# A change to a kernel

A Trainium2 kernel in raw Bass. Each change is traced through the code before it is run; then its result is given, and at the end why.

## The inputs

From the reference program:

~~~python
D_MODEL = 2048
BATCH = 1
SEQ = 1024
DEPTH = 1
DEC_BATCH = 8
DEC_SEQ = 8
PAST_LEN = 1024
PAGE_SIZE = 128
HEAD_DIM = 128
DIL_PAIRS = ((128, 1), (512, 4), (2048, 16))
N_GROUPS_A = len(DIL_PAIRS)
HEADS_PER_GROUP_A = 4
N_QH_A = N_GROUPS_A * HEADS_PER_GROUP_A
N_KVH_A = HEADS_PER_GROUP_A
WIDTH_A = HEADS_PER_GROUP_A * HEAD_DIM
WINDOW_MAX = 2048
N_QH_B = 8
N_KVH_B = 2
WIDTH_B = N_QH_B * HEAD_DIM
N_IDX_HEADS = 4
IDX_DIM = 64
TOPK_MAX = 256
BLOCK = 128
ROPE_THETA = 10000.0
EPS = 1e-6
SPLIT_SIZES = (N_QH_A * HEAD_DIM, N_KVH_A * HEAD_DIM, N_KVH_A * HEAD_DIM, WIDTH_A,
               N_QH_B * HEAD_DIM, N_KVH_B * HEAD_DIM, N_KVH_B * HEAD_DIM, WIDTH_B,
               N_IDX_HEADS * IDX_DIM, IDX_DIM, N_IDX_HEADS, D_MODEL, D_MODEL)
D_IN = sum(SPLIT_SIZES)
kernel_name = 'hybrid_dilated_dsa_gated_decode_step'
_drawn_inputs = setup_inputs
def setup_inputs(seed: int = 0) -> dict:
    key = jax.random.key(seed)
    ks = jax.random.split(key, 20)
    n_pages = PAST_LEN // PAGE_SIZE
    n_pool = (5 * DEC_BATCH * n_pages + 3) // 4
    win_buf = min(WINDOW_MAX, PAST_LEN)
    def nrm(k, shape, s=1.0):
        return s * jax.random.normal(k, shape, jnp.float32)
    page_table = jax.random.permutation(ks[7], n_pool)[: DEC_BATCH * n_pages].reshape(DEC_BATCH, n_pages).astype(jnp.int32)
    return {
        'x_prompt': nrm(ks[0], (BATCH, SEQ, D_MODEL)),
        'x_sample': nrm(ks[1], (DEC_BATCH, DEC_SEQ, D_MODEL)),
        'cache_win_k': nrm(ks[2], (DEPTH, DEC_BATCH, win_buf, N_KVH_A, HEAD_DIM)),
        'cache_win_v': nrm(ks[3], (DEPTH, DEC_BATCH, win_buf, N_KVH_A, HEAD_DIM)),
        'cache_k': nrm(ks[4], (DEPTH, n_pool, PAGE_SIZE, N_KVH_B, HEAD_DIM)),
        'cache_v': nrm(ks[5], (DEPTH, n_pool, PAGE_SIZE, N_KVH_B, HEAD_DIM)),
        'cache_idx_k': nrm(ks[6], (DEPTH, n_pool, PAGE_SIZE, IDX_DIM)),
        'page_table': page_table,
        'c_prompt': nrm(ks[8], (BATCH, D_MODEL)),
        'c_sample': nrm(ks[9], (DEC_BATCH, D_MODEL)),
        'g_norm': 1.0 + nrm(ks[10], (DEPTH, D_MODEL), 0.02),
        'w_ada': nrm(ks[11], (DEPTH, D_MODEL, 3 * D_MODEL), D_MODEL ** -0.5),
        'b_ada': nrm(ks[12], (DEPTH, 3 * D_MODEL), 0.02),
        'w_in': nrm(ks[13], (DEPTH, D_MODEL, D_IN), D_MODEL ** -0.5),
        'w_pa': nrm(ks[14], (DEPTH, WIDTH_A, D_MODEL), WIDTH_A ** -0.5),
        'w_pb': nrm(ks[15], (DEPTH, WIDTH_B, D_MODEL), WIDTH_B ** -0.5),
        'w_out': nrm(ks[16], (DEPTH, D_MODEL, D_MODEL), D_MODEL ** -0.5),
        'g_final': 1.0 + nrm(ks[17], (D_MODEL,), 0.02),
    }
def setup_inputs(seed=0):
    import zlib
    import numpy as np
    out = dict(_drawn_inputs(seed))
    spreads = {}
    factors = {'g_norm': 3.166, 'g_final': 2.826}
    for name, (base, spread) in spreads.items():
        noise = np.random.default_rng([zlib.crc32(name.encode()), seed]).standard_normal(out[name].shape)
        drawn = base * np.exp(spread * noise) if base else spread * noise
        out[name] = __import__('jax').numpy.asarray(drawn.astype(out[name].dtype))
    for name, factor in factors.items():
        out[name] = (out[name] * factor).astype(out[name].dtype)
    return out
~~~

## The kernel

This version passes the check below. Parts that the changes do not touch are left out, as marked.

~~~python
from contextlib import ExitStack
import numpy as np
import concourse.bass as bass
from concourse import mybir
F32 = mybir.dt.float32
F32R = mybir.dt.float32r
BF16 = mybir.dt.bfloat16
I32 = mybir.dt.int32
ALU = mybir.AluOpType
ACT = mybir.ActivationFunctionType
AX = mybir.AxisListType.X
P = 128
# ... lines 13 to 24 left out
HA, HB, KVB, GRP = 4, 8, 2, 3
# ... lines 26 to 44 left out
def shape_tables():
# ... lines 46 to 86 left out
    same = (np.arange(96)[:, None] % 32 == np.arange(P)[None] % 32)
    t["same"] = same.astype(np.float32)
# ... lines 89 to 92 left out
def decode_step(nc, ins, outs, scr):
    ctx = ExitStack()
    with ctx:
# ... lines 96 to 100 left out
        banks = ctx.enter_context(nc.psum_tensor("banks", [P, 8, 512], F32))
# ... lines 102 to 237 left out
        def leave_act(act, t, par, earlier, func):
            need(act, col_stored[par], 16 * earlier)
# ... lines 240 to 243 left out
        def leave_rotated(dve, t, par, earlier, rotated, half, rows=P, plain=0, between=None):
            need(dve, col_stored[par], 16 * earlier)
# ... lines 246 to 287 left out
        mask_b = at("mask_b", [P, 15 * P], BF16, A0 + 122368)
        keep_f = at("keep_f", [P, SEQ], F32, A0 + 126208)
        keep_b = at("keep_b", [P, 2, SEQ], BF16, A0 + 130304)
        mx = at("mx", [P, 96], F32, A0 + 134400)
        nmx = at("nmx", [P, 96], F32, A0 + 134784)
        lsum = at("lsum", [P, 96], F32, A0 + 135168)
        rinv = at("rinv", [P, 96], F32, A0 + 135552)
        v_t = at("v_t", [P, HA + KVB, TOK], F32, A0 + 135936)
        kiT = at("kiT", [ID, TOK], F32, A0 + 162048)
        k_tok = at("k_tok", [P, TT, VW], F32, A0 + 166400)
        ki_tok = at("ki_tok", [P, TT, ID], F32, A0 + 194048)
        mask_f = at("mask_f", [P, 15 * P], F32, A0 + 196352)
        kv_landed = sem("kv_landed")
        kv_turned = sem("kv_turned")
        kv_act = sem("kv_act")
        kv_dve = sem("kv_dve")
        kv_stored = sem("kv_stored")
        mask_cast = sem("mask_cast")
        q_landed = [sem(f"q_landed{i}") for i in range(2)]
        keep_landed = sem("keep_landed")
        keep_cast = sem("keep_cast")
        s_done = sem("s_done")
        mx_set = sem("mx_set")
        nmx_set = sem("nmx_set")
        exp_done = sem("exp_done")
        groups_added = sem("groups_added")
        rinv_set = sem("rinv_set")
        t_done = sem("t_done")
        t_out = sem("t_out")
        pv_done = sem("pv_done")
        o_out = sem("o_out")
        o_t_set = sem("o_t_set")
        att_stored = [sem(f"att_stored{i}") for i in range(2)]
        JOBS = []
        for i in range(QT):
            for a in range(HA):
                JOBS += [("A", i, a), ("B", i, 2 * a), ("B", i, 2 * a + 1)]
        NJ = len(JOBS)
        PER = HA + HB
        blocks_of = lambda n: JOBS[n][1] + 1
        SEG = lambda i: ((2, i + 1, 0), (1, min(5, i + 1), 8), (0, min(2, i + 1), 13))
        width_of = lambda n: (sum(s[1] for s in SEG(JOBS[n][1])) if JOBS[n][0] == "A" else JOBS[n][1] + 1) * P
        s_bank = lambda n: 0 if JOBS[n][0] == "A" else 4
        exps_before = lambda n, kind: max([m + 1 for m in range(n) if JOBS[m][0] == kind], default=0)
        a_jobs = lambda n: sum(JOBS[m][0] == "A" for m in range(n))
        T_BANK, O_BANK = 6, 7
        USES = []
        for n in range(NJ + 4):
            if 1 <= n <= NJ:
                USES.append(("w", n - 1, 0))
                if blocks_of(n - 1) > 4:
                    USES.append(("w", n - 1, 1))
            if n >= 3 and (n - 3) % PER == PER - 1:
                USES += [("o", (n - 3) // PER, g) for g in range(3)]
        use_no = {u: x for x, u in enumerate(USES)}
        def flat(bank, rows, width):
            return banks[0:rows, bank:bank + (width + 511) // 512, :].rearrange("p b n -> p (b n)")[:, 0:width]
        def sp_attention(sp):
            sp.wait_ge(chunk_done, 3 * N_PROJ)
            sp.wait_ge(col_stored[0], 16 * ((N_PROJ + 1) // 2))
            sp.wait_ge(col_stored[1], 16 * (N_PROJ // 2))
            sp.wait_ge(mask_stored, 16 * len(PICKS))
            proj = scr["proj"]
            tiles = lambda t, n: proj[t:t + n].rearrange("m p n -> p m n")
            sp.dma_start(k_t[:, 0:HA, :], tiles(T_KA, HA)).then_inc(kv_landed, 16)
            sp.dma_start(v_t[:, 0:HA, :], tiles(T_VA, HA)).then_inc(kv_landed, 16)
            sp.dma_start(k_t[:, HA:, :], tiles(T_KB, KVB)).then_inc(kv_landed, 16)
            sp.dma_start(v_t[:, HA:, :], tiles(T_VB, KVB)).then_inc(kv_landed, 16)
            sp.dma_start(kiT[:], proj[2, 0:ID, :]).then_inc(kv_landed, 16)
            sp.dma_start(mask_f[:], ins["mask_p"]).then_inc(kv_landed, 16)
            def store_outputs(i):
                sp.wait_ge(t_out, use_no["o", i, 2] + 1)
                sp.dma_start(scr["att"][:, :, i * P:(i + 1) * P].rearrange("m p n -> p m n"), o_t[:, i % 2])\
                    .then_inc(att_stored[i % 2], 16)
            for i in range(QT):
                need(sp, s_done, PER * (i - 1))
                for dst, first, n in ((0, T_QA, GRP * HA), (GRP * HA, T_QB, HB)):
                    sp.dma_start(q_tile[:, i % 2, dst:dst + n, :],
                                 proj[first:first + n, :, i * P:(i + 1) * P].rearrange("m p n -> p m n"))\
                        .then_inc(q_landed[i % 2], 16)
# ... lines 368 to 376 stand in the diff
            store_outputs(QT - 2)
            store_outputs(QT - 1)
            sp_sample(sp)
        def act_attention(act):
            for t in range(TT):
                rows = ROWS_OF(t)
                act.wait_ge(kv_turned, t + 1)
                b0 = 4 * (t % 2)
                nc.scalar.copy(k_tok[0:rows, t, 0:HA * HD], banks[0:rows, b0, :]).then_inc(kv_act, 1)
                nc.scalar.copy(v_tok[0:rows, t, 0:HA * HD], banks[0:rows, b0 + 1, :]).then_inc(kv_act, 1)
            act.wait_ge(kv_act, 2 * TT)
            act.wait_ge(kv_dve, 3 * TT)
            for src, cols, big, small in ((k_tok, (0, 512), "win_k_prompt", "win_k_sample"),
                                          (v_tok, (0, 512), "win_v_prompt", "win_v_sample"),
                                          (k_tok, (512, 768), "k_prompt", "k_sample"),
                                          (v_tok, (512, 768), "v_prompt", "v_sample"),
                                          (ki_tok, (0, ID), "idx_k_prompt", "idx_k_sample")):
                a, b = cols
                act.dma_start(flat_rows(outs[big]).rearrange("(t p) n -> p t n", p=P), src[:, 0:QT, a:b])\
                    .then_inc(kv_stored, 16)
                act.dma_start(flat_rows(outs[small]), src[0:SMP, QT, a:b]).then_inc(kv_stored, 16)
            for n in range(NJ + 4):
                if n < NJ:
                    act.wait_ge(nmx_set, n + 1)
                    need(act, t_done, 0 if n < 2 else last_use(n - 2) + 1)
                    nc.scalar.activation(p_buf[:, n % 2, 0:width_of(n)], flat(s_bank(n), P, width_of(n)), ACT.Exp,
                                         bias=nmx[:, n:n + 1], scale=SCALE, accum_out=lsum[:, n:n + 1])\
                        .then_inc(exp_done, 1)
                if ("w", n - 1, 1) in use_no:
                    x = use_no["w", n - 1, 1]
                    act.wait_ge(t_done, x + 1)
                    nc.scalar.copy(p_t[:, (n - 1) % 2, 512:blocks_of(n - 1) * P],
                                   banks[:, T_BANK, 0:(blocks_of(n - 1) - 4) * P]).then_inc(t_out, 1)
            act_sample(act)
        def last_use(n):
            return use_no["w", n, 1] if blocks_of(n) > 4 else use_no["w", n, 0]
        def flat_rows(ap):
            return ap.rearrange("l b t n -> (l b t) n" if len(ap.shape) == 4 else "l b t h d -> (l b t) (h d)")
        def pool_attention(pool):
            def cast_keep(i):
                pool.wait_ge(keep_landed, 16 * (i - 1))
                need(pool, s_done, PER * (i - 1))
                nc.gpsimd.tensor_copy(keep_b[:, i % 2, 0:(i + 1) * P], keep_f[:, 0:(i + 1) * P]).then_inc(keep_cast, 1)
            pool.wait_ge(kv_landed, 6 * 16)
            nc.gpsimd.tensor_copy(mask_b[:], mask_f[:]).then_inc(mask_cast, 1)
            for n in range(NJ):
# ... lines 423 to 429 stand in the diff
                    off = (i + 1) * P
                    for seg in SEG(i)[1:]:
                        w = seg[1] * P
                        dst = p_buf[:, n % 2, (i + 1) * P - w:(i + 1) * P]
                        nc.gpsimd.tensor_tensor(dst, dst, p_buf[:, n % 2, off:off + w], ALU.add)\
                            .then_inc(groups_added, 1)
                        off += w
                        pool.wait_ge(groups_added, 2 * a_jobs(n) + seg_no(seg))
            pool_sample(pool)
        def seg_no(seg):
            return 2 - seg[0]
        def dve_attention(dve):
            for t in range(TT):
                rows = ROWS_OF(t)
                dve.wait_ge(kv_turned, t + 1)
                b0 = 4 * (t % 2) + 2
                nc.vector.tensor_copy(k_tok[0:rows, t, 512:768], banks[0:rows, b0, 0:256]).then_inc(kv_dve, 1)
                nc.vector.tensor_copy(v_tok[0:rows, t, 512:768], banks[0:rows, b0, 256:512]).then_inc(kv_dve, 1)
                nc.vector.tensor_copy(ki_tok[0:rows, t, :], banks[0:rows, b0 + 1, 0:ID]).then_inc(kv_dve, 1)
            for n in range(NJ + 4):
                if n < NJ:
                    dve.wait_ge(s_done, n + 1)
                    nc.vector.tensor_reduce(mx[:, n:n + 1], flat(s_bank(n), P, width_of(n)), AX, ALU.max)\
                        .then_inc(mx_set, 1)
                    dve.wait_ge(mx_set, n + 1)
                    nc.vector.tensor_scalar(nmx[:, n:n + 1], mx[:, n:n + 1], -SCALE, None, ALU.mult).then_inc(nmx_set, 1)
                m = n - 1
                if 0 <= m < NJ:
                    dve.wait_ge(t_done, use_no["w", m, 0] + 1)
                    need(dve, pv_done, m - 1)
                    w = min(4, blocks_of(m)) * P
                    nc.vector.tensor_copy(p_t[:, m % 2, 0:w], banks[:, T_BANK, 0:w]).then_inc(t_out, 1)
                    dve.wait_ge(exp_done, m + 1)
                    nc.vector.reciprocal(rinv[:, m:m + 1], lsum[:, m:m + 1]).then_inc(rinv_set, 1)
                m = n - 2
                if 0 <= m < NJ:
                    kind, i, h = JOBS[m]
                    dve.wait_ge(pv_done, m + 1)
                    dve.wait_ge(rinv_set, m + 1)
                    need(dve, t_done, 0 if i < 2 else use_no["o", i - 2, 2] + 1)
                    c0 = (h if kind == "A" else HA + h) * HD
                    nc.vector.tensor_scalar(o_tok[:, i % 2, c0:c0 + HD], banks[:, O_BANK, 0:HD], rinv[:, m:m + 1],
                                            None, ALU.mult).then_inc(o_out, 1)
                if n >= 3 and (n - 3) % PER == PER - 1:
                    i = (n - 3) // PER
                    need(dve, att_stored[i % 2], 16 * (i // 2))
                    for g in range(3):
                        dve.wait_ge(t_done, use_no["o", i, g] + 1)
                        nc.vector.tensor_copy(o_t[:, i % 2, 4 * g:4 * g + 4, :],
                                              banks[:, T_BANK, :].rearrange("p (m n) -> p m n", m=4)).then_inc(t_out, 1)
            dve_sample(dve)
        def pe_attention(pe):
            pe.wait_ge(kv_landed, 6 * 16)
            pe.wait_ge(chunk_free, 3 * N_PROJ)
            for t in range(TT):
                rows = ROWS_OF(t)
                if t >= 2:
                    pe.wait_ge(kv_act, 2 * (t - 1))
                    pe.wait_ge(kv_dve, 3 * (t - 1))
                b0 = 4 * (t % 2)
                for bank, src, h0, n, c0 in ((0, k_t, 0, HA, 0), (1, v_t, 0, HA, 0), (2, k_t, HA, KVB, 0),
                                             (2, v_t, HA, KVB, 256)):
                    for h in range(n):
                        nc.tensor.transpose(banks[0:rows, b0 + bank, c0 + h * P:c0 + (h + 1) * P],
                                            src[:, h0 + h, t * P:t * P + rows], ident[:])
                nc.tensor.transpose(banks[0:rows, b0 + 3, 0:ID], kiT[:, t * P:t * P + rows], ident[0:ID, 0:ID])\
                    .then_inc(kv_turned, 1)
            pe.wait_ge(kv_act, 2 * TT)
            pe.wait_ge(kv_dve, 3 * TT)
            pe.wait_ge(mask_cast, 1)
            def pieces(start, width):
                a = start
                while a < start + width:
                    b = min(start + width, (a // 512 + 1) * 512)
                    yield a, b
                    a = b
            def scores(n):
                kind, i, h = JOBS[n]
                if n % PER == 0:
                    pe.wait_ge(q_landed[i % 2], 32 * (i // 2 + 1))
# ... lines 510 to 552 left out
            for n in range(NJ + 4):
# ... lines 554 to 561 left out
                if n >= 3 and (n - 3) % PER == PER - 1:
                    i = (n - 3) // PER
                    pe.wait_ge(o_out, PER * (i + 1))
# ... lines 565 to 586 left out
        same = at("same", [96, P], F32, H0 + 60544)
# ... lines 588 to 599 left out
        row_s = at("row_s", [P, 16], F32, V0 + 12416)
        MXA, MXB, MX3, MXC, NMA, NMB, LA, LB, RA, RB = 0, 1, 2, 5, 6, 7, 8, 9, 10, 11
# ... lines 602 to 606 left out
        st_out = [sem(f"st_out{i}") for i in range(2)]
# ... lines 608 to 615 left out
        la_sum = sem("la_sum")
        pva_done = sem("pva_done")
        o_row_set = sem("o_row_set")
        ra_set = sem("ra_set")
# ... lines 620 to 623 left out
        KU, SU = 12, 18
# ... lines 625 to 642 left out
        def sp_sample_early(sp):
# ... lines 644 to 652 left out
            sp.dma_start(same[:], ins["same"]).then_inc(smp_landed, 16)
# ... lines 654 to 657 left out
        def sp_sample(sp):
# ... lines 659 to 665 left out
            sp.wait_ge(st_out[0], NB * SU // 2)
            sp.wait_ge(st_out[1], NB * SU // 2)
# ... lines 668 to 689 left out
                                      rep_b[:, bass.ds(b, 1), :].rearrange("p o n -> p (o n)")).then_inc(prep_set, 1)
            prepare(0, 0, 0, False)
            prepare(1, 1, 0, False)
            with pool.Fori(1, NB // 2) as i:
                prepare(2 * i, 0, i, False)
                prepare(2 * i + 1, 1, i, False)
            pool_merge(pool)
        def key_group(j):
            return j // 2, j % 2
        def act_sample(act):
            def keys_out(base):
                for j in range(1, KU, 2):
                    h, half = key_group(j)
                    act.wait_ge(st_done, base + j + 1)
                    nc.scalar.copy(kp_t[:, h, half * 512:(half + 1) * 512], banks[:, 7, :]).then_inc(st_out[1], 1)
            keys_out(0)
            def body(b, par, half, last):
                act.wait_ge(nma_set, b + 1)
                if not isinstance(b, int) or b >= 1:
                    act.wait_ge(so_done, b)
                nc.scalar.activation(pa_s[:], flat(0, 96, NK), ACT.Exp, bias=row_s[0:96, NMA:NMA + 1], scale=SCALE,
                                     accum_out=row_s[0:96, LA:LA + 1]).then_inc(ea_done, 1)
                act.wait_ge(nmb_set, b + 1)
                nc.scalar.activation(pb_s[:], flat(3, SMP, NK), ACT.Exp, bias=row_s[0:SMP, NMB:NMB + 1], scale=SCALE,
                                     accum_out=row_s[0:SMP, LB:LB + 1]).then_inc(eb_done, 1)
                base = b * SU + KU
                if not last:
                    keys_out(base)
                else:
                    base = base - KU
                act.wait_ge(st_done, base + KU + 3)
                nc.scalar.copy(pb_t[:, 0:PAGES, :], banks[:, 6, :].rearrange("p (c r) -> p c r", c=PAGES))\
                    .then_inc(st_out[0], 1)
                act.wait_ge(st_done, base + KU + 4)
                nc.scalar.copy(pb_t[0:SMP, PAGES, :], banks[0:SMP, 7, 0:SMP]).then_inc(st_out[1], 1)
            each_sequence(act, body)
            act_merge(act)
        def dve_sample(dve):
            def keys_out(base):
                for j in range(0, KU, 2):
                    h, half = key_group(j)
                    dve.wait_ge(st_done, base + j + 1)
                    nc.vector.tensor_copy(kp_t[:, h, half * 512:(half + 1) * 512], banks[:, 6, :])\
                        .then_inc(st_out[0], 1)
            keys_out(0)
            def outputs_out(b, use):
                dve.wait_ge(st_done, use + 1)
                for h in range(HA):
                    last_i = nc.vector.tensor_copy(o_s[:, h, bass.ds(b * NT, NT)],
                                                   banks[:, 6, h * (32 + NT):h * (32 + NT) + NT])
                last_i.then_inc(st_out[0], 1)
                dve.wait_ge(st_done, use + 2)
                nc.vector.tensor_copy(o_s[:, HA:, bass.ds(b * NT, NT)],
                                      banks[:, 7, 0:SMP].rearrange("p (m n) -> p m n", n=NT)).then_inc(st_out[1], 1)
            def body(b, par, half, last):
                col1 = lambda c, r0=0, r1=96: row_s[r0:r1, c:c + 1]
                def link(ins_, sem_, per, k):
                    ins_.then_inc(sem_, 1)
                    dve.wait_ge(sem_, b * per + k)
                dve.wait_ge(sa_done, b + 1)
                link(nc.vector.tensor_reduce(col1(MXA), flat(0, 96, NK), AX, ALU.max), sa_step, 3, 1)
                for g in range(GRP):
                    last_i = nc.vector.tensor_copy(row_s[0:32, MX3 + g:MX3 + g + 1], col1(MXA, 32 * g, 32 * g + 32))
                link(last_i, sa_step, 3, 2)
                link(nc.vector.tensor_reduce(row_s[0:32, MXC:MXC + 1], row_s[0:32, MX3:MX3 + GRP], AX, ALU.max),
                     sa_step, 3, 3)
                for g in range(GRP):
                    last_i = nc.vector.tensor_scalar(col1(NMA, 32 * g, 32 * g + 32), row_s[0:32, MXC:MXC + 1], -SCALE,
                                                     None, ALU.mult)
                last_i.then_inc(nma_set, 1)
                dve.wait_ge(sb_done, b + 1)
                link(nc.vector.tensor_reduce(col1(MXB, 0, SMP), flat(3, SMP, NK), AX, ALU.max), sb_step, 1, 1)
                nc.vector.tensor_scalar(col1(NMB, 0, SMP), col1(MXB, 0, SMP), -SCALE, None, ALU.mult)\
                    .then_inc(nmb_set, 1)
                base = b * SU + KU
                if not isinstance(b, int) or b >= 1:
                    outputs_out(b - 1, base - 2)
                if not last:
                    keys_out(base)
                else:
                    base = base - KU
                dve.wait_ge(eb_done, b + 1)
                nc.vector.reciprocal(col1(RB, 0, SMP), col1(LB, 0, SMP)).then_inc(rb_set, 1)
                dve.wait_ge(la_sum, b + 1)
                nc.vector.reciprocal(col1(RA, 0, P), banks[:, 2, 256:257]).then_inc(ra_set, 1)
                by_group = lambda rows, bank, a, c: banks[0:rows, bank, a:a + 96 * c].rearrange(
                    "p (c g r) -> p c r g", c=c, g=GRP)
                dve.wait_ge(st_done, base + KU + 1)
                nc.vector.tensor_reduce(pa_t[:, 0:5, :], by_group(P, 6, 0, 5), AX, ALU.add).then_inc(st_out[0], 1)
                dve.wait_ge(st_done, base + KU + 2)
                nc.vector.tensor_reduce(pa_t[:, 5:8, :], by_group(P, 7, 0, 3), AX, ALU.add)
                nc.vector.tensor_reduce(pa_t[0:SMP, 8:9, :], by_group(SMP, 7, 288, 1), AX, ALU.add)\
                    .then_inc(st_out[1], 1)
                dve.wait_ge(ra_set, b + 1)
                dve.wait_ge(pva_done, b + 1)
                nc.vector.tensor_scalar(oa_row[:], banks[:, 1, 0:HD], col1(RA, 0, P), None, ALU.mult)\
                    .then_inc(o_row_set, 1)
                dve.wait_ge(rb_set, b + 1)
                dve.wait_ge(so_done, b + 1)
                nc.vector.tensor_scalar(ob_row[:], banks[0:SMP, 3, 0:HD], col1(RB, 0, SMP), None, ALU.mult)\
                    .then_inc(o_row_set, 1)
            each_sequence(dve, body)
            outputs_out(NB - 1, NB * SU - 2)
            dve_merge(dve)
        def pe_sample(pe):
            def turn_keys(base, earlier, par):
                for j in range(KU):
                    h, half = key_group(j)
                    if not isinstance(earlier, int) or earlier + j // 2 > 0:
                        pe.wait_ge(st_out[j % 2], earlier + j // 2)
                    src = win_k[par] if h < HA else pool_k[par]
                    c0 = (h if h < HA else h - HA) * HD
                    for q in range(4):
                        tr = nc.tensor.transpose(banks[:, 6 + j % 2, q * P:(q + 1) * P],
                                                 src[:, 4 * half + q, c0:c0 + HD], ident[:])
                    tr.then_inc(st_done, 1)
            pe.wait_ge(t_out, len(USES))
            pe.wait_ge(raw_landed[0], RAW)
            turn_keys(0, 0, 0)
            def turn_outputs():
                nc.tensor.transpose(banks[:, 6, 0:P], oa_row[:], ident[:]).then_inc(st_done, 1)
                nc.tensor.transpose(banks[:, 7, 0:SMP], ob_row[:], ident[0:SMP, 0:SMP]).then_inc(st_done, 1)
            def strips():
                return (0, 512, 0), (512, 1024, 1), (1024, NK, 2)
            def body(b, par, half, last):
                pe.wait_ge(prep_set, 7 * b + 7)
                earlier = b * (SU // 2) + KU // 2
                first = isinstance(b, int) and b == 0
                for x in range(2):
                    pe.wait_ge(st_out[x], earlier - (not first))
                if not isinstance(b, int) or b >= 1:
                    pe.wait_ge(o_row_set, b * 2)
                for a, z, bank in strips():
                    dst = banks[0:96, bank, 0:z - a]
                    for h in range(HA):
                        keys = kp_t[:, h, a:z] if a < PAST else k_t[:, h, SEQ:TOK]
                        nc.tensor.matmul(dst, qa_pad[:, par, h, :], keys, start=(h == 0), stop=False)
                    mask = mask_sb[:, a:z] if a < PAST else maskn[:, par, :]
                    mm = nc.tensor.matmul(dst, identb[0:96, 0:96], mask, start=False, stop=True)
                mm.then_inc(sa_done, 1)
                for a, z, bank in strips():
                    for kv in range(KVB):
                        keys = kp_t[:, HA + kv, a:z] if a < PAST else k_t[:, HA + kv, SEQ:TOK]
                        nc.tensor.matmul(banks[32 * kv:32 * kv + 32, 3 + bank, 0:z - a],
                                         qb_own[:, par, 4 * kv:4 * kv + 4, :].rearrange("p h t -> p (h t)"), keys,
                                         start=True, stop=False, skip_group_check=True)
                    mm = nc.tensor.matmul(banks[0:SMP, 3 + bank, 0:z - a], rep_own[:, par, :], keep_sb[:, a:z],
                                          start=False, stop=True, skip_group_check=True)
                mm.then_inc(sb_done, 1)
                if not first:
                    turn_outputs()
                if not last:
                    pe.wait_ge(raw_landed[1 - par], (half + (1 + par)) * RAW)
                    turn_keys(b * SU + KU, earlier, 1 - par)
                    used = KU // 2
# ... lines 845 to 852 stand in the diff
                        n = min(P, NK - c * P)
                        tr = nc.tensor.transpose(banks[0:n, 6 + x, (c - tiles[0]) * 96:(c - tiles[0] + 1) * 96],
# ... lines 855 to 862 stand in the diff
                                                 pb_s[:, c * P:c * P + n], ident[0:SMP, 0:SMP])
                    tr.then_inc(st_done, 1)
                for h in range(HA):
                    for c in range(PAGES + 1):
                        v = win_v[par][:, c, h * HD:(h + 1) * HD] if c < PAGES else v_tok[0:SMP, QT, h * HD:(h + 1) * HD]
                        w = pa_t[0:P if c < PAGES else SMP, c, :]
                        mm = nc.tensor.matmul(banks[32 * h:32 * h + 32, 1, 0:HD], w, v, start=(c == 0),
                                              stop=(c == PAGES), skip_group_check=True)
                mm.then_inc(pva_done, 1)
                for x in range(2):
                    pe.wait_ge(st_out[x], earlier + used + 2)
                for kv in range(KVB):
                    c0 = (HA + kv) * HD
                    for c in range(PAGES + 1):
                        v = pool_v[par][:, c, kv * HD:(kv + 1) * HD] if c < PAGES else v_tok[0:SMP, QT, c0:c0 + HD]
                        w = pb_t[0:P if c < PAGES else SMP, c, kv * 32:(kv + 1) * 32]
                        mm = nc.tensor.matmul(banks[32 * kv:32 * kv + 32, 3, 0:HD], w, v, start=(c == 0),
                                              stop=(c == PAGES), skip_group_check=True)
                mm.then_inc(so_done, 1)
            each_sequence(pe, body)
            pe.wait_ge(o_row_set, 2 * NB)
            for x in range(2):
                pe.wait_ge(st_out[x], NB * SU // 2 - 1)
            turn_outputs()
            pe_merge(pe)
        KA, KB_ = HA, HB
        KO = KA + KB_
        o_hi = at("o_hi", [P, KO, TOK], F32R, A0)
        o_lo = at("o_lo", [P, KO, TOK], F32R, A0 + 52224)
        o_in = at("o_in", [P, 2, TOK], F32, A0 + 104448)
        z_in = at("z_in", [P, 2, TOK], F32, A0 + 113152)
        og = at("og", [P, 2, TOK], F32, A0 + 121856)
        ua_g = at("ua_g", [P, 2, 384], F32, A0 + 130560)
        ub_g = at("ub_g", [P, 2, 384], F32, A0 + 133632)
        gates = at("gates", [P, 2, 2, TOK], F32, W0 + 40960)
        merged = at("merged", [P, 2, TOK], F32, W0 + 58368)
        m_in = at("m_in", [P, 4, TOK], F32, W0 + 40960)
        x_col = at("x_col", [P, 2, TT, P], F32, W0 + 40960)
        r_col = at("r_col", [P, 2, TOK], F32, W0 + 50176)
        r_tok = at("r_tok", [P, 2, TT, P], F32, W0 + 58880)
        sq_sum = at("sq_sum", [P, KT, TT], F32, W0 + 68096)
        y_row = at("y_row", [P, TT, D], F32, A0)
        g_row = at("g_row", [P, D], F32, A0 + TT * D * 4)
        oz_landed = [sem(f"oz_landed{i}") for i in range(2)]
        og_set = sem("og_set")
        o_hi_set = sem("o_hi_set")
        o_lo_set = sem("o_lo_set")
        u_landed = sem("u_landed")
        u_hi_set = sem("u_hi_set")
        u_lo_set = sem("u_lo_set")
        gate_landed = [sem(f"gate_landed{i}") for i in range(2)]
        u_done = sem("u_done")
        u_out = sem("u_out")
        m_set = sem("m_set")
        m_stored = [sem(f"m_stored{i}") for i in range(2)]
        m_landed = [sem(f"m_landed{i}") for i in range(4)]
        m_hi_set = sem("m_hi_set")
        m_lo_set = sem("m_lo_set")
        v_landed = sem("v_landed")
        v_hi_set = sem("v_hi_set")
        v_lo_set = sem("v_lo_set")
        y_done = sem("y_done")
        y_out = sem("y_out")
        r_set = sem("r_set")
        r_turned = sem("r_turned")
        r_stored = [sem(f"r_stored{i}") for i in range(2)]
        x_col_landed = [sem(f"x_col_landed{i}") for i in range(2)]
        r_added = sem("r_added")
        r_squared = sem("r_squared")
        r_summed = sem("r_summed")
        row_landed = [sem(f"row_landed{i}") for i in range(TT)]
        g_landed = sem("g_landed")
        y_ssum = sem("y_ssum")
        y_root = sem("y_root")
        y_rstd = sem("y_rstd")
        y_norm = sem("y_norm")
        y_stored = sem("y_stored")
        def column_tiles(eng, body):
            body(0, 0, 0)
            body(1, 1, 0)
# ... lines 943 to 1057 left out
        def dve_merge(dve):
# ... lines 1059 to 1163 left out
            for n, (rows, a, b) in enumerate(((P, 0, QT), (SMP, QT, TT))):
                dve.wait_ge(y_root, n + 1)
                nc.vector.reciprocal(rstd[0:rows, a:b], rstd[0:rows, a:b]).then_inc(y_rstd, 1)
# ... lines 1167 to 1174 left out
        def pe_merge(pe):
# ... lines 1176 to 1181 left out
            for x in range(2):
                pe.wait_ge(st_out[x], NB * SU // 2)
# ... lines 1184 to 1466 left out
        def _(dve):
# ... lines 1468 to 1474 left out
            def scale_rows(s, par, rows):
                dve.wait_ge(x_root, s + 1)
                nc.vector.reciprocal(rstd[0:rows, par:par + 1], rstd[0:rows, par:par + 1]).then_inc(x_rstd, 1)
# ... lines 1478 to 1670 left out
~~~

## The check

Each version is built for the chip and then run in the instruction-level simulator with its race detector on. The run must end, and the outputs must be finite and agree with the reference within bounds. A version can fail by a data race, a semaphore race, a deadlock, NaN or inf, wrong values, a read of memory that it has not written, or a refusal by the build. The simulator fills memory that was never written with NaN and refuses most reads of bytes that still belong to an earlier tile.

## Change 1, to the kernel above

~~~diff
--- before.py
+++ after.py
@@ -368,9 +368,9 @@
                 if i >= 2:
                     need(sp, keep_cast, i - 2)
                     sp.dma_start(keep_f[:, 0:(i + 1) * P], scr["keep"][i - 2][:, 0:(i + 1) * P]).then_inc(keep_landed, 16)
-                if i == 1:
+                if i == 3:
                     sp_sample_early(sp)
-                if i == 2:
+                if i == 5:
                     sp_sample_early2(sp)
                 if i >= 2:
                     store_outputs(i - 2)
@@ -423,7 +423,7 @@
                 kind, i, _ = JOBS[n]
                 if n % PER == 0 and 2 <= i + 1 < QT:
                     cast_keep(i + 1)
-                if n == PER:
+                if n == 4 * PER:
                     pool_sample_early(pool)
                 if kind == "A":
                     pool.wait_ge(exp_done, n + 1)
@@ -845,8 +845,6 @@
                 else:
                     used = 0
                 pe.wait_ge(ea_done, b + 1)
-                nc.tensor.matmul(banks[:, 2, 256:257], same[:], row_s[0:96, LA:LA + 1], start=True, stop=True)\
-                    .then_inc(la_sum, 1)
                 for x, tiles in ((0, range(0, 5)), (1, range(5, 9))):
                     pe.wait_ge(st_out[x], earlier + used)
                     for c in tiles:
@@ -855,8 +853,11 @@
                                                  pa_s[:, c * P:c * P + n], ident[0:96, 0:96])
                     tr.then_inc(st_done, 1)
                 pe.wait_ge(eb_done, b + 1)
+                pe.wait_ge(st_out[0], earlier + used + 1)
+                pe.wait_ge(st_out[1], earlier + used + 1)
+                nc.tensor.matmul(banks[:, 2, 256:257], same[:], row_s[0:96, LA:LA + 1], start=True, stop=True)\
+                    .then_inc(la_sum, 1)
                 for x, tiles in ((0, range(0, 8)), (1, range(8, 9))):
-                    pe.wait_ge(st_out[x], earlier + used + 1)
                     for c in tiles:
                         n = min(P, NK - c * P)
                         tr = nc.tensor.transpose(banks[0:n, 6 + x, (c - tiles[0]) * SMP:(c - tiles[0] + 1) * SMP],
~~~

### Trace

1. The hunks in order.
   - SP attention loop: `sp_sample_early(sp)` moves from `i == 1` to `i == 3`, `sp_sample_early2(sp)` from `i == 2` to `i == 5`. These touch `smp_landed`, `same` and lines left out.
   - Pool attention loop: `pool_sample_early(pool)` moves from `n == PER` to `n == 4 * PER`, that is from job 12 to job 48.
   - PE sample body, before the `pa_s` transposes: the matmul into `banks[:, 2, 256:257]` that increments `la_sum` is removed.
   - PE sample body, after `eb_done`: both waits `st_out[x], earlier + used + 1` now stand ahead of the re-inserted matmul, and leave the loop over `x`.

2. Can the later SP calls starve the pool? PER = 12 and QT = 8. At i = 5 SP needs `s_done` 48 and `keep_cast` 3. The pool runs `cast_keep(i + 1)` at n = 12, 24, 36, 48 before its early call, so three casts exist after n = 36. `s_done` 48 covers jobs 0 to 47, whose group adds the pool has already issued before n = 48. `store_outputs(2)`, at i = 4, needs output tile 2, whose jobs end at 35. So SP can reach both calls even if the pool waits for them at job 48. The former pairing, SP at i = 2 with `s_done` 12 and pool at job 12, had the same shape.

3. Are the early loads' bytes still in use at the later place? The bodies and addresses are left out. The calls only move later on their queues, still ahead of `sp_sample` and `pool_sample`, and `same` is still loaded before `sp_sample`. Nothing printed places a new reader before them.

4. Is the moved matmul legal? Its operands and output are unchanged: `same[:]` is [96, 128], `row_s[0:96, LA:LA + 1]` one column, output one float32 column in bank 2. The Trainium skill's PSUM page says a starting matmul clears the written bits of its bank and quadrants but not the data, so scores held there would not be erased. `ea_done` is still awaited earlier, so `LA` is set. That part closes.

5. Semaphore counts for `st_out[0]` at b = 0. `keys_out(0)` on DVE increments it for j = 0, 2, 4, 6, 8, 10, giving 6. In the body `earlier = 0 * 9 + 6 = 6`; `last` is false with several sequences, so `turn_keys` runs and `used = 6`. DVE's second `keys_out(base)` gives 6 more: 12. `outputs_out` is skipped at b = 0. ACT's odd groups give `st_out[1]` 12 likewise.

6. PE then passes `st_out[x] >= 12`, issues the `pa_s` transposes and brings `st_done` to base + KU + 2 = 26 (12 first keys, 12 next keys, 2 for pa). After `eb_done` it runs `pe.wait_ge(st_out[0], earlier + used + 1)`, that is 13, and the same for `st_out[1]`, before issuing the matmul that increments `la_sum`.

7. Who raises `st_out[0]` to 13? On DVE it is `nc.vector.tensor_reduce(pa_t[:, 0:5, :], ...).then_inc(st_out[0], 1)`. Ahead of it on the same queue stand `dve.wait_ge(la_sum, b + 1)` and the reciprocal of `banks[:, 2, 256:257]`. At b = 0 that wait asks for `la_sum` 1, whose only printed increment is PE's moved matmul.

8. Could ACT supply the thirteenth increment instead? Its copy `pb_t[:, 0:PAGES, :]` increments `st_out[0]`, but first waits `st_done, base + KU + 3` = 27. `st_done` 27 comes from the `pb_s` transposes, which PE issues after the blocked wait. `st_out[1]` is closed the same way: its increment follows the second `pa_t` reduce on DVE, or ACT's copy behind 28. Other sums agree: 9 per sequence matches `NB * SU // 2` at the end, so no spare increment exists.

9. In the old order the matmul preceded the `pa_s` transposes, so `la_sum` rose before PE needed any `pa_t` reduction. That order is gone. The cycle is PE waiting for 13 from DVE, DVE waiting for `la_sum` 1 from PE, ACT waiting for 27 from PE.

10. Weighing: the SP and pool moves show no fault in the printed lines, with their bodies unseen. The cycle is met at the first sequence, on every schedule, before any output of the sample part. The forecast is a hang.

Verdict before the run: it deadlocks (chance of passing: 2 in 100).

### Result

The version deadlocked.

~~~text
DeadlockException: Deadlock detected!
simulate(): machine quiescent with 11 timeline(s) still parked — deadlock:
  Core 0: ACT waits for PE, PE waits for ACT.
  The program has branches, so an instruction said to be still to come may never run.
  Core 0: ACT is stuck at I-4336 (TensorCopy, kernel.py:721): st_done (Sem181) is 26 and must be >= 27. PE I-12033 (Matmult, kernel.py:863) would add 1, but comes 9 instructions after I-12024, where PE is stuck; 45 more instructions would add to it.
  Core 0: PE is stuck at I-12024 (EventSemaphore, just before kernel.py:858): st_out0 (Sem182) is 12 and must be >= 13. ACT I-4336 (TensorCopy, kernel.py:721) would add 1, but ACT is stuck at it; 23 more instructions would add to it.
  Core 0: PL is stuck at I-14056 (FusedRegOps, just before kernel.py:686): sb_done (Sem185) is 1 and must be >= 2. PE I-12137 (Matmult, kernel.py:836) would add 1, but comes 95 instructions after I-12024, where PE is stuck; 2 more instructions would add to it.
  Core 0: DVE is stuck at I-7
~~~

## Trying a fix

Steps 6 to 8 found this: PE at line 858 has `st_out0` 12 and needs 13, ACT has `st_done` 26 and needs 27. DVE's message line is cut. The `la_sum` matmul must precede both waits; after `eb_done` keeps its later place.

~~~diff
--- before.py
+++ after.py
@@ -854,8 +854,8 @@
                     tr.then_inc(st_done, 1)
                 pe.wait_ge(eb_done, b + 1)
+                nc.tensor.matmul(banks[:, 2, 256:257], same[:], row_s[0:96, LA:LA + 1], start=True, stop=True)\
+                    .then_inc(la_sum, 1)
                 pe.wait_ge(st_out[0], earlier + used + 1)
                 pe.wait_ge(st_out[1], earlier + used + 1)
-                nc.tensor.matmul(banks[:, 2, 256:257], same[:], row_s[0:96, LA:LA + 1], start=True, stop=True)\
-                    .then_inc(la_sum, 1)
                 for x, tiles in ((0, range(0, 8)), (1, range(8, 9))):
                     for c in tiles:
~~~

`la_sum` now needs only `ea_done`, `eb_done` and the key counts, none of which depends on a `pa_t` reduction. DVE can then raise both `st_out` counts to 13, PE issues the `pb_s` transposes, and ACT gets 27. No count changes, and `used = 0` in the last sequence works alike. The remaining risk is a race from the later early loads, whose bodies are left out; the attention part did run to its end, so a pass is likely. Chance of passing: 89 in 100.

The patched version passed the check.

The run confirms the cure, though not on a chip; no run tested the early-load moves alone. The patch gives up the matmul's place behind the two `st_out` waits. "must precede both waits" is too strong: DVE's `la_sum` wait and `RA` reciprocal could follow its `pa_t` reductions instead. "needs only" omits `prep_set` and `raw_landed`, and from `b = 1` `o_row_set`, which follows the previous sequence's reductions. From `b = 1` `ea_done` and the key counts follow them too, so "none of which depends on a `pa_t` reduction" holds only for the reductions of the same sequence; that is enough to break the cycle.

## Why change 1 failed

The rule, from the code, is that a wait must not need an increment that itself waits for something issued later on the waiting engine. Before the change the `la_sum` matmul stood ahead of the waits that need DVE's `pa_t` reductions, which kept these lines safe. A chip would hang too: the Trainium skill's page on hangs lists unsatisfiable semaphore waits as a cause.

The trace in hindsight. The forecast was right, and steps 6 to 8 decided it. The message names ACT as the next incrementer of `st_out0`, while step 7 names DVE; the code supports DVE as the intended one, and step 8 closes ACT's way. The patched version agrees, since it changes only where PE issues the matmul. Step 3 rested on left-out bodies and addresses. The patched version keeps the later SP and pool calls, so that doubt closes as far as the simulator shows.

To carry over. When a producer is moved behind a wait, list what its consumer's engine issues after waiting for that producer, and check that none of those instructions gives, directly or through another engine, the increment that this wait needs.
